# A change to a kernel

A Trainium2 kernel in raw Bass. Each change is traced through the code before it is run; then its result is given, and at the end why.

## The inputs

From the reference program:

~~~python
D_MODEL = 1024
BATCH = 1
SEQ = 512
DEPTH = 2
CHUNK = 64
HEAD_DIM = 64
ATTN_HEADS = 8
ATTN_KV_HEADS = 2
ATTN_GROUP = ATTN_HEADS // ATTN_KV_HEADS
WINDOW = 128
WINDOW_CHUNKS = WINDOW // CHUNK
HGRN_HEADS = 8
HGRN_K = 64
HGRN_V = 64
ATTN_WIDTH = ATTN_HEADS * HEAD_DIM
ATTN_KV_WIDTH = ATTN_KV_HEADS * HEAD_DIM
HGRN_KW = HGRN_HEADS * HGRN_K
HGRN_WIDTH = HGRN_HEADS * HGRN_V
MIX_WIDTH = ATTN_WIDTH + HGRN_WIDTH
IN_COLS = ATTN_WIDTH + 2 * ATTN_KV_WIDTH + 2 * HGRN_KW + 2 * HGRN_WIDTH
D_FF = 2816
REL_BUCKETS = 32
REL_MAX_DIST = 128
NORM_EPS = 1e-6
NEG_INF = -1e30
kernel_name = 'hymba_swa_sink_hgrn2_macaron_sandwich'
_drawn_inputs = setup_inputs
def setup_inputs(seed: int = 0) -> dict:
    key = jax.random.key(seed)
    ks = jax.random.split(key, 12)
    f32 = jnp.float32
    x = jax.random.normal(ks[0], (BATCH, SEQ, D_MODEL), f32)
    norm_gains = 1.0 + 0.05 * jax.random.normal(ks[1], (DEPTH, 6, D_MODEL), f32)
    w_ffn_in = jax.random.normal(ks[2], (DEPTH, 2, D_MODEL, 2 * D_FF), f32) * D_MODEL ** -0.5
    w_ffn_out = jax.random.normal(ks[3], (DEPTH, 2, D_FF, D_MODEL), f32) * D_FF ** -0.5
    w_in = jax.random.normal(ks[4], (DEPTH, D_MODEL, IN_COLS), f32) * D_MODEL ** -0.5
    w_out = jax.random.normal(ks[5], (DEPTH, MIX_WIDTH, D_MODEL), f32) * MIX_WIDTH ** -0.5
    attn_sinks = 0.5 * jax.random.normal(ks[6], (DEPTH, ATTN_HEADS), f32)
    attn_out_gain = 1.0 + 0.05 * jax.random.normal(ks[7], (DEPTH, ATTN_WIDTH), f32)
    rel_bias = 0.5 * jax.random.normal(ks[8], (REL_BUCKETS, ATTN_HEADS), f32)
    hgrn_lb_logits = 0.5 * jax.random.normal(ks[9], (DEPTH, HGRN_KW), f32)
    hgrn_norm_gain = 1.0 + 0.05 * jax.random.normal(ks[10], (DEPTH, HGRN_WIDTH), f32)
    return {'x': x, 'norm_gains': norm_gains, 'w_ffn_in': w_ffn_in, 'w_ffn_out': w_ffn_out,
            'w_in': w_in, 'w_out': w_out, 'attn_sinks': attn_sinks, 'attn_out_gain': attn_out_gain,
            'rel_bias': rel_bias, 'hgrn_lb_logits': hgrn_lb_logits, 'hgrn_norm_gain': hgrn_norm_gain}
def setup_inputs(seed=0):
    import zlib
    import numpy as np
    out = dict(_drawn_inputs(seed))
    spreads = {}
    factors = {'attn_sinks': 8.0}
    for name, (base, spread) in spreads.items():
        noise = np.random.default_rng([zlib.crc32(name.encode()), seed]).standard_normal(out[name].shape)
        drawn = base * np.exp(spread * noise) if base else spread * noise
        out[name] = __import__('jax').numpy.asarray(drawn.astype(out[name].dtype))
    for name, factor in factors.items():
        out[name] = (out[name] * factor).astype(out[name].dtype)
    return out
~~~

## The kernel

This version passes the check below. Parts that the changes do not touch are left out, as marked.

~~~python
from contextlib import ExitStack
import numpy as np
import concourse.bass as bass
from concourse import mybir
from concourse.alu_op_type import AluOpType as ALU
ACT = mybir.ActivationFunctionType
F32 = mybir.dt.float32
F32R = mybir.dt.float32r
U32 = mybir.dt.uint32
AX_X = mybir.AxisListType.X
P = 128
DEPTH, SEQ, D_MODEL, D_FF = 2, 512, 1024, 2816
HEADS, HEAD_DIM, CHUNK = 8, 64, 64
WINDOW = 2 * CHUNK
KT = D_MODEL // P
FT = D_FF // P
NT = HEADS // 2
# ... lines 18 to 30 left out
F, Q, QA, I = range(4)
RELS = WINDOW + CHUNK - 1
RAW_SLOTS, SPLIT_SLOTS, PROJ_BANKS, SQ_SLOTS = 4, 4, 4, 2
TILES = 8
CW = TILES * P
DOWN_CHUNKS = -(-FT // TILES)
FFN_IN, FFN_OUT = 2 * FT, KT * DOWN_CHUNKS
# ... lines 38 to 40 left out
C_KV = C_DOWN0 + FFN_OUT
C_GROUP0 = C_KV + KV_CHUNKS
C_GROUPS = C_GROUP0 + 4
C_OUT = C_GROUPS + 4 * NT
C_UP1 = C_OUT + KT
C_DOWN1 = C_UP1 + FFN_IN
LAYER_CHUNKS = C_DOWN1 + FFN_OUT
# ... lines 48 to 52 left out
J_GROUPS = J_GROUP0 + 4
J_OUT = J_GROUPS + 4 * NT
J_UP1 = J_OUT + KT
J_DOWN1 = J_UP1 + FFN_IN
LAYER_JOBS = J_DOWN1 + KT
# ... lines 58 to 75 stand in the diff
    rel = np.arange(RELS) - (WINDOW - 1)
# ... lines 77 to 89 left out
    return np.eye(P, dtype=np.uint32)
def build_program(nc, xT, stream, params, sinks, rel_bias, one_hot, masks, out):
    with ExitStack() as ctx:
        def sb(name, shape, dt=F32, scope=ctx):
            return scope.enter_context(nc.sbuf_tensor(name, shape, dt))
        def sem(name):
            return ctx.enter_context(nc.semaphore(name))
        X = sb("X", [P, KT, SEQ])
        HHI = sb("HHI", [P, KT, SEQ], F32R)
        HLO = sb("HLO", [P, KT, SEQ], F32R)
        RAW = sb("RAW", [P, RAW_SLOTS, CW])
        WHI = sb("WHI", [P, SPLIT_SLOTS, CW], F32R)
        WLO = sb("WLO", [P, SPLIT_SLOTS, CW], F32R)
        Y = sb("Y", [P, KT, SEQ])
        R = sb("R", [P, SEQ])
        RP = sb("RP", [P, SEQ])
        SS = sb("SS", [P, SEQ])
        SQ = sb("SQ", [P, SQ_SLOTS, SEQ])
        TMP = sb("TMP", [P, SEQ])
        UB = sb("UB", [P, SEQ])
        ones = sb("ones", [P, P])
# ... lines 111 to 125 stand in the diff
            ULO = sb("ULO", [P, FT, SEQ], F32R, ffn_scope)
        kT = sb("kT", [P, CHUNK + SEQ])
        vT = sb("vT", [P, CHUNK + SEQ])
        vwin = sb("vwin", [P, 8, P])
        SM = sb("SM", [P, 2 * HCHUNKS, P])
        S = sb("S", [P, 8 * WINDOW + 8])
        PT = sb("PT", [P, 8, P])
        PROJ = sb("PROJ", [P, 4, SEQ])
        GATE = sb("GATE", [P, 4, SEQ])
        KE = sb("KE", [P, SEQ])
        QE = sb("QE", [P, 2, SEQ])
        TREE_F = sb("TREE_F", [P, TREE[NLEV]])
        KHT = sb("KHT", [P, HCHUNKS, P])
        VTOK = sb("VTOK", [P, HCHUNKS, P])
        ST = sb("ST", [P, HCHUNKS - 1, HEAD_DIM])
# ... lines 141 to 144 left out
        SIGF, SIGNF, SIGQ, FG = (GATE[:, n, :] for n in range(4))
        bank = [ctx.enter_context(nc.psum_tensor(f"bank{n}", [P, SEQ], F32)) for n in range(4)]
# ... lines 147 to 149 left out
        rel_rows = SM[0:HEADS, :, :].rearrange("p a b -> p (a b)")[:, 0:RELS]
        oh_sb = PROJ[0:BUCKETS, 0, 0:RELS]
        rel_sb = small[0:BUCKETS, 0, :]
        w_dma = [sem(f"w_dma{n}") for n in range(RAW_SLOTS)]
        w_hi = sem("w_hi")
        w_split = sem("w_split")
        w_used = sem("w_used")
        proj_free = sem("proj_free")
        sq_done = sem("sq_done")
        sq_free = sem("sq_free")
        const_dma = sem("const_dma")
        mask_dma = sem("mask_dma")
        x_dma = [sem(f"x_dma{n}") for n in range(KT // 2)]
        const_ready = sem("const_ready")
        setup = sem("setup")
# ... lines 165 to 171 stand in the diff
        four_full = sem("four_full")
        half_full = sem("half_full")
        half_sq = sem("half_sq")
        half_sum = sem("half_sum")
        pre_sum = sem("pre_sum")
        pre_r = sem("pre_r")
        post_r = sem("post_r")
# ... lines 179 to 195 left out
        staged = sem("staged")
# ... lines 197 to 211 left out
        yh_r = sem("yh_r")
# ... lines 213 to 221 stand in the diff
            sp.dma_start(rel_sb, rel_bias).then_inc(const_dma, 16)
            sp.dma_start(oh_sb, one_hot).then_inc(const_dma, 16)
            sp.dma_start(par[:, :, 0:P_SINK], params).then_inc(const_dma, 16)
# ... lines 225 to 236 left out
            for half in range(2):
# ... lines 238 to 240 left out
                sp.dma_start(bias[half * 64:half * 64 + 64, :, :], src).then_inc(setup_dma, 16)
            with sp.Fori(1, DEPTH * LAYER_CHUNKS // RAW_SLOTS) as i:
# ... lines 243 to 252 stand in the diff
            pool.memset(ones[:], 1.0)
            pool.memset(block_ones[:], 0.0)
            pool.memset(ident[:], 0.0)
            pool.drain()
            for h in range(2):
                pool.memset(block_ones[64 * h:64 * h + 64, 64 * h:64 * h + 64], 1.0)
                pool.drain()
            pool.affine_select(out=ident[:], in_=ident[:], compare_op=ALU.not_equal, fill=1.0, base=0,
                               pattern=[[-1, P]], channel_multiplier=1)
# ... lines 262 to 296 stand in the diff
                for c in range(C_GROUP0, C_GROUPS + 2):
                    split_lo(L, c, cols=CW // 2 if c < C_GROUPS else CW)
                for t in range(NT):
# ... lines 300 to 302 left out
                    pool.tensor_tensor(RP[:], RP[:], SQ[:, 0, :], ALU.add).then_inc(sq_free, 1)
                    split_lo(L, C_GROUPS + 4 * t + 4)
                    split_lo(L, C_GROUPS + 4 * t + 5)
                for c in range(C_OUT + 2, C_UP1):
# ... lines 307 to 315 stand in the diff
                n = c % RAW_SLOTS
                assert per % RAW_SLOTS == 0
                act.wait_ge(w_dma[n], (L * (LAYER_CHUNKS // RAW_SLOTS) + i * (per // RAW_SLOTS) + (c // RAW_SLOTS + 1)) * 16)
                act.wait_ge(w_used, L * LAYER_CHUNKS + i * per + (c + 1))
                act.activation(WHI[:, n, 0:cols], RAW[:, n, 0:cols], ACT.Copy).then_inc(w_hi, 1)
            def square(L, q, src):
                act.wait_ge(sq_free, L * LAYER_SQ + (q + 1))
                act.activation(SQ[:, q % 2, :], src, ACT.Square).then_inc(sq_done, 1)
            def rsqrt_mean(dst, src, count):
# ... lines 325 to 363 stand in the diff
                            act.wait_ge(proj_free, L * LAYER_JOBS + i * 4 + (j0 + b + 1 + PROJ_BANKS))
                            act.wait_ge(sq_free, L * LAYER_SQ + i * 4 + (q + 1))
                            act.activation(SQ[:, q % 2, :], Y[:, i * 4 + b, :], ACT.Square).then_inc(sq_done, 1)
                body(0, False)
# ... lines 368 to 394 stand in the diff
                act.preload_act_table_set("natural_log_exp_and_others")
# ... lines 396 to 417 left out
            def mixer(L):
# ... lines 419 to 492 left out
                down(L, 1, C_OUT, J_OUT, 1, k_outer=True)
# ... lines 494 to 500 stand in the diff
        @block.tensor
        def _(pe):
            def chunk(L, c, tiles, hi, lo, b, i=0, per=0, h_sem=None, h_value=None,
                      ready=True, done=True, signal=w_used, w=None, rhs_w=None):
                slot = c % SPLIT_SLOTS
                assert per % SPLIT_SLOTS == 0
                if ready:
                    pe.wait_ge(w_split, L * LAYER_CHUNKS + i * per + (c + 1 + RAW_SLOTS))
                dst = bank[b][:] if w is None else bank[b][:, w]
                for at, k, first, last in tiles:
                    if h_sem is not None:
                        pe.wait_ge(h_sem, h_value + (k + 1))
                    lhs = slice(at * P, at * P + P)
                    rhs_hi, rhs_lo = (a[:, k, :] if rhs_w is None else a[:, k, rhs_w] for a in (hi, lo))
                    pe.matmul(dst, WHI[:, slot, lhs], rhs_hi, start=first, stop=False)
                    pe.matmul(dst, WHI[:, slot, lhs], rhs_lo, start=False, stop=False)
                    ins = pe.matmul(dst, WLO[:, slot, lhs], rhs_hi, start=False, stop=last)
                if done:
                    ins.then_inc(signal, 1)
# ... lines 520 to 537 stand in the diff
                pe.wait_ge(*squares)
# ... lines 539 to 589 stand in the diff
                        chunk(L, c0 + n, FULL, HHI, HLO, n, i, 4)
# ... lines 591 to 597 stand in the diff
                    ks = FULL[4 * (n % 2):4 * (n % 2) + 4]
# ... lines 599 to 605 left out
                for t in range(NT):
# ... lines 607 to 611 left out
                    def head_pairs(at, keys, moving):
                        for c in range(HCHUNKS):
                            for h in range(2):
                                rows = slice(64 * h, 64 * h + 64)
                                ins = pe.matmul(at(h, c), KE[rows, c * P:c * P + keys], moving(rows, c), start=True, stop=True)
                        ins.then_inc(lv_full, 1)
# ... lines 618 to 624 stand in the diff
                        m = HALVES[l]
# ... lines 626 to 631 left out
                            pe.wait_ge(ya_ready, it + 1)
# ... lines 633 to 639 stand in the diff
                            return pair[LEVEL_PAIR[l]][0:keys, first:first + P // 2].rearrange("p (b m) -> p b m", m=m)
                        def moving(rows, c):
# ... lines 642 to 648 stand in the diff
                            ins = pe.matmul(bank[4 + n // 4][rows, (n % 4) * P:(n % 4) * P + P],
# ... lines 650 to 704 left out
                    for c in range(HCHUNKS):
                        for h in range(2):
                            rows = slice(64 * h, 64 * h + 64)
# ... lines 708 to 714 stand in the diff
                            ins = pe.matmul(bank[6][rows, c * P:c * P + P], ST[rows, c - 1, :], QE[rows, t % 2, c * P:c * P + P],
                                            start=False, stop=c == HCHUNKS - 1)
# ... lines 717 to 727 stand in the diff
        @block.vector
        def _(dve):
# ... lines 730 to 737 left out
            def add_square(L, q, n):
                dve.drain()
                dve.wait_ge(sq_done, L * LAYER_SQ + (q + n + 1))
                sq = SQ[:, (q + n) % 2, :]
                if n == 0:
# ... lines 743 to 783 stand in the diff
                    take(L, c, Y[:, m, :], bank[m % 4][:], scale=False,
                         four=(2, m) if k_outer and m < 4 else None).then_inc(proj_free, 1)
                    add_square(L, Q_POST[s], m)
                dve.wait_ge(half_sq, L * 3 + (s + 1))
                dve.tensor_copy(Y[:, KT - 1, HALVES_OF[0]], bank[5][:, 0:HALF])
            def ffn(L, s):
                c0, j0, c1, j1 = ((C_UP0, J_UP0, C_DOWN0, J_DOWN0), None, (C_UP1, J_UP1, C_DOWN1, J_DOWN1))[s]
                pre(L, s)
                def body(i, first):
# ... lines 793 to 811 left out
            def mixer(L):
# ... lines 813 to 821 left out
                dve.wait_ge(setup_dma, 48)
# ... lines 823 to 829 stand in the diff
                    dve.tensor_tensor(TREE_F[:, 0:TREE[1]], pairs[:, :, 0], pairs[:, :, 1], ALU.mult)
                    dve.tensor_tensor(QE[:, t % 2, :], PROJ[:, Q, :], FG, ALU.mult)
# ... lines 832 to 845 stand in the diff
                    bias_t = bias[:, t:t + 1, :]
# ... lines 847 to 884 left out
                    def pick(l):
# ... lines 886 to 888 left out
                        dve.drain()
# ... lines 890 to 896 stand in the diff
                    widen(1)
# ... lines 898 to 923 left out
                def z_low(k):
                    dve.wait_ge(z_hi, L * KT + (k + 1))
                    dve.tensor_tensor(HLO[:, k, :], Y[:, k, :], HHI[:, k, :], ALU.subtract).then_inc(z_lo, 1)
# ... lines 927 to 950 stand in the diff
            dve.drain()
            dve.tensor_tensor(lbw[:, 0, :], par[:, 0, P_LB:P_LB + NT], top, ALU.subtract)
            dve.tensor_tensor(lbw[:, 1, :], par[:, 1, P_LB:P_LB + NT], top, ALU.subtract).then_inc(setup, 1)
            dve.wait_ge(setup_pe, 1)
            dve.tensor_copy(rel_rows, bank[0][0:HEADS, 0:RELS]).then_inc(setup, 1)
            dve.wait_ge(setup_act, 1)
            dve.tensor_tensor(lbw[:, 4, :], lbw[:, 2, :], lbw[:, 3, :], ALU.add)
            dve.drain()
            dve.reciprocal(lbw[:, 5, :], lbw[:, 4, :])
            dve.drain()
# ... lines 961 to 965 left out
            dve.drain()
# ... lines 967 to 1005 stand in the diff
# ... lines 1006 to 1018 left out
        order = [t + NT * half for t in range(NT) for half in range(2)]
        shape = w.shape
        w = w.reshape(shape[:axis] + (HEADS, HEAD_DIM) + shape[axis + 1:])
        return np.take(w, order, axis=axis).reshape(shape)
    width, kv = HEADS * HEAD_DIM, 2 * HEAD_DIM
    parts = []
# ... lines 1025 to 1081 left out
~~~

## The check

Each version is built for the chip and then run in the instruction-level simulator with its race detector on. The run must end, and the outputs must be finite and agree with the reference within bounds. A version can fail by a data race, a semaphore race, a deadlock, NaN or inf, wrong values, a read of memory that it has not written, or a refusal by the build. The simulator fills memory that was never written with NaN and refuses most reads of bytes that still belong to an earlier tile. The race detector takes semaphore waits and drains, with what follows from them, as order. Queue order serves between TensorE's matmuls and transposes, except in the row-tile case below; on another engine it does not order a compute instruction's write after an earlier compute instruction's read, whatever the distance. It also counts as data races, when nothing orders them, two engines on one PSUM bank and 32-partition quadrant, reads included; two matmuls from different row tiles of one tiling mode into one bank and quadrant; and two Pool instructions in which different Q7 cores both read or both write the same 16 partitions, the cores being counted from each operand's start partition. A wait on an engine's compute instruction covers its earlier compute instructions. Most reads of SBUF or PSUM bytes last written under another tensor's name are refused, padding included.

## Change 1, to the kernel above

~~~diff
--- before.py
+++ after.py
@@ -58,18 +58,24 @@
 HALF = SEQ // 2
 HALVES_OF = [slice(0, HALF), slice(HALF, SEQ)]
 SPLIT_TILES = 4
-LAST_SPLIT = 2
-EARLY_TILES = 3
+TOTAL_AFTER = 4
 INPUT_PARTS = [(k, w) for w in HALVES_OF for k in range(SPLIT_TILES)] + \
     [(k, slice(0, SEQ)) for k in range(SPLIT_TILES, KT)]
+FIRST_PARTS = [(k, slice(0, SEQ)) for k in range(KT)]
 XT = len(INPUT_PARTS)
-POOL_TILES = [3, 4, 5, 6]
-LAST_ORDER = [k for k in range(KT) if k not in POOL_TILES] + POOL_TILES
+BATCHES = [[0], [1, 2], [3], [4], [5, 6], [7], [8, 9], [10, 11]]
+LAST = 3 * DEPTH - 1
+def parts_of(g):
+    return INPUT_PARTS if g > 0 else FIRST_PARTS
+def x_part(g, p):
+    return (g - 1) * XT + p + 1
+def hi_part(g, p):
+    return (KT + (g - 1) * XT if g > 0 else 0) + p + 1
+POOL_TILES = [1, 3, 5, 7]
 Q_PRE = [0, 16, 36]
 Q_YA = 24
 Q_POST = [8, 28, 44]
 LAYER_SQ = 52
-POOL_SQ = 5
 P_GAIN, P_YA, P_YH, P_LB, P_SINK = 0, 6 * KT, 6 * KT + NT, 6 * KT + 2 * NT, 6 * KT + 3 * NT
 P_COLS = P_SINK + NT
 def t5_bucket_one_hot():
@@ -111,15 +117,12 @@
         block_ones = sb("block_ones", [P, P])
         ident = sb("ident", [P, P])
         par = sb("par", [P, DEPTH, P_COLS])
-        cur = sb("cur", [P, P_COLS])
         bias = sb("bias", [P, NT, WINDOW])
         mask_sb = sb("mask_sb", [P, NPICK * (P // 2) + P], U32)
         diag_sb = mask_sb[:, NPICK * (P // 2):]
         eps = sb("eps", [P, 1])
         lbw = sb("lbw", [P, 6, NT])
         lb_all = sb("lb_all", [P, DEPTH, 2 * NT])
-        lb = sb("lb", [P, 2 * NT])
-        out_gain = sb("out_gain", [P, KT])
         small = sb("small", [P, 3, 8])
         with ExitStack() as ffn_scope:
             UHI = sb("UHI", [P, FT, SEQ], F32R, ffn_scope)
@@ -165,7 +168,6 @@
         setup_act = sem("setup_act")
         setup_pe = sem("setup_pe")
         setup_dma = sem("setup_dma")
-        cur_ready = sem("cur_ready")
         x_ready = sem("x_ready")
         h_hi = sem("h_hi")
         h_lo = sem("h_lo")
@@ -213,9 +215,11 @@
         z_ready = sem("z_ready")
         z_hi = sem("z_hi")
         z_lo = sem("z_lo")
+        out_first = sem("out_first")
+        out_second = sem("out_second")
         last_scaled = sem("last_scaled")
+        pool_out = sem("pool_out")
         stored = sem("stored")
-        held = sem("held")
         block = ctx.enter_context(nc.Block())
         @block.sync
         def _(sp):
@@ -243,10 +247,14 @@
                 for n in range(RAW_SLOTS):
                     sp.wait_ge(w_split, i * RAW_SLOTS + (n + 1))
                     sp.dma_start(RAW[:, n, :], stream[i * RAW_SLOTS + n]).then_inc(w_dma[n], 16)
-            for n, k in enumerate(LAST_ORDER):
-                sp.wait_ge(x_ready, XT * (3 * DEPTH) + LAST_SPLIT + n + 1)
-                sp.dma_start(out[:, k, :], X[:, k, :]).then_inc(stored, 16)
-            sp.wait_ge(stored, 16 * KT)
+            for w, own, other in ((HALVES_OF[0], out_first, out_first), (HALVES_OF[1], out_second, pool_out)):
+                done = {own: 0, other: 0}
+                for k in range(KT):
+                    signal = other if own is not other and k in POOL_TILES else own
+                    done[signal] += 1
+                    sp.wait_ge(signal, done[signal])
+                    sp.dma_start(out[:, k, w], X[:, k, w]).then_inc(stored, 16)
+            sp.wait_ge(stored, 16 * 2 * KT)
         @block.gpsimd
         def _(pool):
             pool.memset(eps[:], NORM_EPS)
@@ -262,35 +270,32 @@
             pool.drain()
             pool.memset(small[:, 2, 0:1], 0.0).then_inc(w_split, RAW_SLOTS)
             pool.memset(small[:, 2, 1:2], 0.0).then_inc(w_used, SPLIT_SLOTS)
-            pool.memset(small[:, 2, 2:3], 0.0).then_inc(proj_free, PROJ_BANKS - 1)
-            pool.memset(small[:, 2, 6:7], 0.0).then_inc(post_r, 2)
+            pool.memset(small[:, 2, 2:3], 0.0).then_inc(proj_free, PROJ_BANKS)
             pool.memset(small[:, 2, 3:4], 0.0).then_inc(sq_free, SQ_SLOTS)
             pool.memset(small[:, 2, 5:6], 0.0).then_inc(yh_r, 1)
             pool.memset(small[:, 2, 4:5], 0.0).then_inc(const_ready, 1)
-            pool.memset(Y[:, KT // 2:, :], 0.0).then_inc(const_ready, 1)
             def split_lo(L, c, i=0, per=0, cols=CW):
                 n = c % RAW_SLOTS
                 pool.wait_ge(w_hi, L * LAYER_CHUNKS + i * per + (c + 1))
                 pool.tensor_tensor(WLO[:, n, 0:cols], RAW[:, n, 0:cols], WHI[:, n, 0:cols], ALU.subtract)\
                     .then_inc(w_split, 1)
             def pre(L, s, c0):
-                split_lo(L, c0)
-                split_lo(L, c0 + 1)
-                for k in range(1, POOL_SQ):
+                for n in range(3):
+                    split_lo(L, c0 + n)
+                for k in range(1, KT):
                     if k > 1:
                         pool.drain()
                     pool.wait_ge(sq_done, L * LAYER_SQ + (Q_PRE[s] + k + 1))
                     if k == 1:
                         pool.tensor_tensor(SS[:], SQ[:, 0, :], SQ[:, 1, :], ALU.add).then_inc(sq_free, 2)
+                        split_lo(L, c0 + 3)
                     else:
                         pool.tensor_tensor(SS[:], SS[:], SQ[:, k % 2, :], ALU.add).then_inc(sq_free, 1)
-                    if k in (2, 4):
-                        split_lo(L, c0 + k // 2 + 1)
             def split_rest(L, c0, c1):
                 with pool.Fori(0, (c1 - c0) // RAW_SLOTS) as i:
                     for n in range(RAW_SLOTS):
                         split_lo(L, c0 + n, i, RAW_SLOTS)
-            with pool.Fori(0, DEPTH) as L:
+            for L in range(DEPTH):
                 pre(L, 0, C_UP0)
                 split_rest(L, C_UP0 + 4, C_KV)
                 pre(L, 1, C_KV)
@@ -307,9 +312,10 @@
                     split_lo(L, c)
                 pre(L, 2, C_UP1)
                 split_rest(L, C_UP1 + 4, LAYER_CHUNKS)
-            pool.wait_ge(post_r, (3 * DEPTH + 1) * 2)
-            for k in POOL_TILES:
-                pool.tensor_tensor(Y[:, k, :], Y[:, k, :], RP[:], ALU.mult).then_inc(last_scaled, 1)
+            for n, k in enumerate(POOL_TILES):
+                pool.wait_ge(last_scaled, n + 1)
+                pool.tensor_tensor(X[:, k, HALVES_OF[1]], X[:, k, HALVES_OF[1]], Y[:, k, HALVES_OF[1]], ALU.add)\
+                    .then_inc(pool_out, 1)
         @block.scalar
         def _(act):
             def split_hi(L, c, i=0, per=0, cols=CW):
@@ -325,39 +331,65 @@
                 act.activation(dst, src, ACT.Ln, scale=1.0 / count, bias=eps[:, 0:1])
                 act.drain()
                 return act.activation(dst, dst, ACT.Exp, scale=-0.5)
-            def high(L, s, p):
-                k, w = INPUT_PARTS[p]
-                act.wait_ge(x_ready, (L * 3 + s) * XT + (p + 1))
+            def high(g, p):
+                k, w = parts_of(g)[p]
+                if g > 0:
+                    act.wait_ge(x_ready, x_part(g, p))
+                else:
+                    act.wait_ge(x_dma[k // 2], 16)
                 act.activation(HHI[:, k, w], X[:, k, w], ACT.Copy,
-                               scale=cur[:, P_GAIN + 2 * s * KT:][:, k:k + 1]).then_inc(h_hi, 1)
+                               scale=par[:, g // 3, P_GAIN + 2 * (g % 3) * KT:][:, k:k + 1]).then_inc(h_hi, 1)
             def pre(L, s, c0, cols=CW):
-                if s == 0:
+                g = L * 3 + s
+                sq = lambda k: square(L, Q_PRE[s] + k, X[:, k, :])
+                if g == 0:
                     split_hi(L, c0)
-                    act.wait_ge(cur_ready, L + 1)
-                    for p in range(2 * SPLIT_TILES):
-                        high(L, s, p)
-                        if p % 2 == 0 and p < 6:
-                            split_hi(L, c0 + p // 2 + 1)
-                squared = 0
-                for k in range(SPLIT_TILES, KT):
-                    high(L, s, k + SPLIT_TILES)
-                    for _ in range(min(3, k - squared)):
-                        square(L, Q_PRE[s] + squared, X[:, squared, :])
-                        squared += 1
-                    if k == SPLIT_TILES and s > 0:
-                        split_hi(L, c0 + 3)
-                square(L, Q_PRE[s] + KT - 1, X[:, KT - 1, :])
+                    act.wait_ge(const_dma, 16 * 5)
+                    high(g, 0)
+                    high(g, 1)
+                    split_hi(L, c0 + 1)
+                    sq(0)
+                    sq(1)
+                    high(g, 2)
+                    high(g, 3)
+                    split_hi(L, c0 + 2)
+                    sq(2)
+                    high(g, 4)
+                    high(g, 5)
+                    split_hi(L, c0 + 3)
+                    sq(3)
+                    high(g, 6)
+                    high(g, 7)
+                    sq(4)
+                else:
+                    high(g, 4)
+                    split_hi(L, c0 + 3)
+                    high(g, 5)
+                    sq(0)
+                    high(g, 6)
+                    sq(1)
+                    high(g, 7)
+                    high(g, 8)
+                    sq(2)
+                    high(g, 9)
+                    sq(3)
+                    high(g, 10)
+                    high(g, 11)
+                    sq(4)
+                for k in range(5, KT):
+                    sq(k)
                 split_hi(L, c0 + 4, cols=cols)
-                act.wait_ge(pre_sum, L * 3 + (s + 1))
+                act.wait_ge(pre_sum, g + 1)
                 rsqrt_mean(R[:], bank[4][:], D_MODEL).then_inc(pre_r, 1)
             def down(L, s, c0, j0, per, k_outer=False):
+                g = L * 3 + s
                 def body(i, last):
                     for b in range(4):
                         for n in range(per):
                             if k_outer and i == 0:
                                 if b == 0:
                                     split_hi(L, c0 + 5)
-                            elif not (last and b == 3 and n >= per - (1 if s < 2 else 2)):
+                            elif not (last and b == 3 and n >= per - (1 if g < LAST else 2)):
                                 split_hi(L, c0 + b * per + n + 2, i, 4 * per)
                         q = Q_POST[s] + b
                         if not (last and b == 3):
@@ -368,27 +400,21 @@
                 body(1, True)
                 q = Q_POST[s] + KT - 1
                 first, second = HALVES_OF
-                act.wait_ge(half_full, L * 3 + (s + 1))
+                act.wait_ge(half_full, g + 1)
                 act.wait_ge(sq_free, L * LAYER_SQ + (q + 1))
                 act.activation(SQ[:, q % 2, first], bank[5][:, 0:HALF], ACT.Square).then_inc(half_sq, 1)
-                act.wait_ge(half_sum, L * 3 + (s + 1))
-                rsqrt_mean(RP[:, first], bank[4][:, 0:HALF], D_MODEL).then_inc(post_r, 1)
-                if s < 2:
+                act.wait_ge(half_sum, g + 1)
+                rsqrt_mean(bank[7][:, first], bank[4][:, 0:HALF], D_MODEL).then_inc(post_r, 1)
+                if g < LAST:
+                    high(g + 1, 0)
                     split_hi(L, c0 + KT * per + 1)
-                    for p in range(EARLY_TILES if per > 1 else 1):
-                        high(L, s + 1, p)
-                        if p == 0:
-                            split_hi(L, c0 + KT * per + 2)
+                    for p in range(1, SPLIT_TILES):
+                        high(g + 1, p)
+                    split_hi(L, c0 + KT * per + 2)
                 act.wait_ge(w_used, L * LAYER_CHUNKS + (c0 + KT * per + SPLIT_SLOTS))
                 act.activation(SQ[:, q % 2, second], bank[6][:, 0:HALF], ACT.Square).then_inc(sq_done, 1)
-                if s < 2:
-                    for p in range(EARLY_TILES if per > 1 else 1, SPLIT_TILES):
-                        high(L, s + 1, p)
                 act.wait_ge(sq_free, L * LAYER_SQ + (q + 1 + SQ_SLOTS))
-                rsqrt_mean(RP[:, second], bank[7][:, 0:HALF], D_MODEL).then_inc(post_r, 1)
-                if s < 2:
-                    for p in range(SPLIT_TILES, 2 * SPLIT_TILES):
-                        high(L, s + 1, p)
+                rsqrt_mean(bank[7][:, second], bank[4][:, 0:HALF], D_MODEL).then_inc(post_r, 1)
             def ffn(L, s):
                 c0, j0, c1, j1 = ((C_UP0, J_UP0, C_DOWN0, J_DOWN0), None, (C_UP1, J_UP1, C_DOWN1, J_DOWN1))[s]
                 f = s // 2
@@ -494,7 +520,7 @@
             act.preload_act_table_set("natural_log_exp_and_others")
             act.wait_ge(setup, 1)
             act.activation(lbw[:, 2:4, :], lbw[:, 0:2, :], ACT.Exp).then_inc(setup_act, 1)
-            with act.Fori(0, DEPTH) as L:
+            for L in range(DEPTH):
                 ffn(L, 0)
                 mixer(L)
                 ffn(L, 2)
@@ -520,18 +546,25 @@
             def bank_free(L, j, i=0, per=0, back=PROJ_BANKS):
                 pe.wait_ge(proj_free, L * LAYER_JOBS + i * per + (j + 1 + PROJ_BANKS - back))
             FULL = [(k, k, k == 0, k == KT - 1) for k in range(KT)]
-            def four(L, c0, h_sem, h_value, parts, order=(0, 1, 2, 3), between=None):
+            def four(L, c0, hi_sem, hi_value, parts, lo_sem, lo_value, order=(0, 1, 2, 3), between=None):
                 for p, (k, w) in enumerate(parts):
-                    c = k // 2
-                    uses = [n for n, part in enumerate(parts) if part[0] // 2 == c]
-                    pe.wait_ge(h_sem, h_value + (p + 1))
-                    if p == uses[0]:
-                        pe.sem_inc(held)
+                    slot = (c0 + k // 2) % SPLIT_SLOTS
+                    pe.wait_ge(w_split, L * LAYER_CHUNKS + (c0 + k // 2 + 1 + RAW_SLOTS))
+                    pe.wait_ge(hi_sem, hi_value + (p + 1))
                     for j in order:
-                        end = k == KT - 1 and j != order[-1]
-                        chunk(L, c0 + c, [(k % 2 * 4 + j, k, p == 0, k == KT - 1)], HHI, HLO, j,
-                              ready=p == uses[0] and j == order[0], done=end or p == uses[-1] and j == order[-1],
-                              signal=four_full if end else w_used, w=w, rhs_w=w)
+                        lhs = slice((k % 2 * 4 + j) * P, (k % 2 * 4 + j + 1) * P)
+                        pe.matmul(bank[j][:, w], WHI[:, slot, lhs], HHI[:, k, w], start=p == 0, stop=False)
+                        pe.matmul(bank[j][:, w], WLO[:, slot, lhs], HHI[:, k, w], start=False, stop=False)
+                for k in range(KT):
+                    slot = (c0 + k // 2) % SPLIT_SLOTS
+                    pe.wait_ge(lo_sem, lo_value + (k + 1))
+                    for j in order:
+                        lhs = slice((k % 2 * 4 + j) * P, (k % 2 * 4 + j + 1) * P)
+                        ins = pe.matmul(bank[j][:], WHI[:, slot, lhs], HLO[:, k, :], start=False, stop=k == KT - 1)
+                        if k == KT - 1 and j != order[-1]:
+                            ins.then_inc(four_full, 1)
+                        elif k % 2 == 1 and j == order[-1]:
+                            ins.then_inc(w_used, 1)
                     if between is not None:
                         between(k)
             def total(src, b, squares, done, lhs=None):
@@ -539,51 +572,55 @@
                 pe.matmul(bank[b][:], (lhs or ones)[:], src, start=True, stop=True).then_inc(done, 1)
             def pre_total(L, s):
                 def at(k):
-                    if k == KT - 2:
+                    if k == TOTAL_AFTER:
                         total(SS[:], 4, (sq_free, L * LAYER_SQ + (Q_PRE[s] + KT + SQ_SLOTS)), pre_sum)
                 return at
             def down(L, s, c0, j0, width, hi, lo, h=None, k_outer=False):
+                g = L * 3 + s
                 per = -(-width // TILES)
-                for m in range(KT):
-                    b = m % 4
+                first, second = HALVES_OF
+                own = slice(0, HALF)
+                def tiles_of(n):
+                    return [(k - n * TILES, k, k == 0, k == width - 1) for k in range(n * TILES, min(width, (n + 1) * TILES))]
+                for m in range(KT - 1):
                     if k_outer and m < 4:
                         if m == 0:
                             bank_free(L, j0 + 3)
-                            four(L, c0, *h, [(k, slice(0, SEQ)) for k in range(KT)])
+                            four(L, c0, z_hi, L * KT, FIRST_PARTS, z_lo, L * KT)
                         continue
                     bank_free(L, j0 + m)
                     for n in range(per):
-                        tiles = [(k - n * TILES, k, k == 0, k == width - 1)
-                                 for k in range(n * TILES, min(width, (n + 1) * TILES))]
-                        c = c0 + m * per + n
-                        if m < KT - 1:
-                            first = h is not None and m == 0
-                            chunk(L, c, tiles, hi, lo, b, h_sem=h[0] if first else None, h_value=h[1] if first else None)
-                            continue
-                        first, second = HALVES_OF
-                        own = slice(0, HALF)
-                        chunk(L, c, tiles, hi, lo, 5, done=n == per - 1, signal=half_full, w=own, rhs_w=first)
-                pe.wait_ge(sq_free, L * LAYER_SQ + (Q_POST[s] + KT - 1 + SQ_SLOTS))
+                        wait = h is not None and m == 0
+                        chunk(L, c0 + m * per + n, tiles_of(n), hi, lo, m % 4,
+                              h_sem=h[0] if wait else None, h_value=h[1] if wait else None)
+                bank_free(L, j0 + KT - 1)
+                c_last = c0 + (KT - 1) * per
+                for n in range(per):
+                    chunk(L, c_last + n, tiles_of(n), hi, lo, 5, done=n == per - 1, signal=half_full, w=own, rhs_w=first)
+                q = Q_POST[s] + KT - 1
+                pe.wait_ge(sq_free, L * LAYER_SQ + (q + SQ_SLOTS))
                 pe.matmul(bank[4][:, own], ones[:], SS[:, first], start=True, stop=False)
-                pe.matmul(bank[7][:, own], ones[:], SS[:, second], start=True, stop=False)
                 for n in range(per):
-                    tiles = [(k - n * TILES, k, k == 0, k == width - 1)
-                             for k in range(n * TILES, min(width, (n + 1) * TILES))]
-                    c = c0 + (KT - 1) * per + n
+                    tiles = tiles_of(n)
                     if n == 0:
-                        chunk(L, c, tiles[:3], hi, lo, 6, ready=False, done=False, w=own, rhs_w=second)
-                        pe.wait_ge(half_sq, L * 3 + (s + 1))
-                        pe.matmul(bank[4][:, own], ones[:], SQ[:, (Q_POST[s] + KT - 1) % 2, first], start=False, stop=True)\
-                            .then_inc(half_sum, 1)
+                        chunk(L, c_last, tiles[:3], hi, lo, 6, ready=False, done=False, w=own, rhs_w=second)
+                        pe.wait_ge(half_sq, g + 1)
+                        pe.matmul(bank[4][:, own], ones[:], SQ[:, q % 2, first], start=False, stop=True).then_inc(half_sum, 1)
                         tiles = tiles[3:]
-                    chunk(L, c, tiles, hi, lo, 6, ready=False, w=own, rhs_w=second)
-                pe.wait_ge(sq_done, L * LAYER_SQ + (Q_POST[s] + KT))
-                pe.matmul(bank[7][:, 0:HALF], ones[:], SQ[:, (Q_POST[s] + KT - 1) % 2, HALVES_OF[1]], start=False, stop=True)\
-                    .then_inc(sq_free, 1)
+                    if n == per - 1 and per > 1:
+                        pe.wait_ge(post_r, 2 * g + 1)
+                        pe.matmul(bank[4][:, own], ones[:], SS[:, second], start=True, stop=False)
+                    chunk(L, c_last + n, tiles, hi, lo, 6, ready=False, w=own, rhs_w=second)
+                if per == 1:
+                    pe.wait_ge(post_r, 2 * g + 1)
+                    pe.matmul(bank[4][:, own], ones[:], SS[:, second], start=True, stop=False)
+                pe.wait_ge(sq_done, L * LAYER_SQ + (q + 1))
+                pe.matmul(bank[4][:, own], ones[:], SQ[:, q % 2, second], start=False, stop=True).then_inc(sq_free, 1)
             def ffn(L, s):
                 c0, j0, c1, j1 = ((C_UP0, J_UP0, C_DOWN0, J_DOWN0), None, (C_UP1, J_UP1, C_DOWN1, J_DOWN1))[s]
                 bank_free(L, j0 + 2)
-                four(L, c0, h_lo, (L * 3 + s) * XT, INPUT_PARTS, between=pre_total(L, s))
+                g = L * 3 + s
+                four(L, c0, h_hi, hi_part(g, -1), parts_of(g), h_lo, g * KT, between=pre_total(L, s))
                 with pe.Fori(1, FT // 2) as i:
                     for n in range(4):
                         bank_free(L, j0 + n, i, 4)
@@ -591,7 +628,8 @@
                 down(L, s, c1, j1, FT, UHI, ULO, (u_lo, (L * 2 + s // 2) * FT))
             def mixer(L):
                 bank_free(L, J_KV + 2)
-                four(L, C_KV, h_lo, (L * 3 + 1) * XT, INPUT_PARTS, (2, 3, 0, 1), pre_total(L, 1))
+                g = L * 3 + 1
+                four(L, C_KV, h_hi, hi_part(g, -1), parts_of(g), h_lo, g * KT, (2, 3, 0, 1), pre_total(L, 1))
                 for n in range(4):
                     if n % 2 == 0:
                         bank_free(L, J_KV + 1 + n // 2, back=1)
@@ -618,7 +656,6 @@
                     def diagonal():
                         pe.wait_ge(logit_read, it + 1)
                         pe.wait_ge(staged, it * STAGES + 1)
-                        pe.sem_inc(held)
                         head_pairs(lambda h, c: pair[0][:, h * SEQ + c * P:h * SEQ + c * P + P], P,
                                    lambda rows, c: PROJ[rows, Q, c * P:c * P + P])
                     def scores(l):
@@ -633,7 +670,6 @@
                         elif l == 6:
                             pe.wait_ge(lv_used, it * PICKS + 3)
                         pe.wait_ge(staged, it * STAGES + (l + 1))
-                        pe.sem_inc(held)
                         keys = P // 2 if l == NLEV - 1 else P
                         def at(h, c):
                             first = h * SEQ + c * P + l % 2 * (P // 2)
@@ -642,7 +678,6 @@
                             return QE[rows, t % 2, c * P:c * P + P].rearrange("p (b u m) -> p b u m", u=2, m=m)[:, :, 1, :]
                         head_pairs(at, keys, moving)
                     pe.wait_ge(proj_free, L * LAYER_JOBS + (J_GROUP0 + 4 * t + QA + 1 + PROJ_BANKS))
-                    pe.sem_inc(held)
                     for n in range(8):
                         for h in range(2):
                             rows = slice(64 * h, 64 * h + 64)
@@ -708,7 +743,6 @@
                             pe.matmul(bank[6][rows, c * P:c * P + P], VTOK[:, c, rows], SM[:, h * HCHUNKS + c, :],
                                       start=c == 0, stop=False)
                     pe.wait_ge(st_ready, it + 1)
-                    pe.sem_inc(held)
                     for c in range(1, HCHUNKS):
                         for h in range(2):
                             rows = slice(64 * h, 64 * h + 64)
@@ -717,11 +751,11 @@
                     ins.then_inc(o_full, 1)
                 total(YSQ[:], 7, (yh_sq, L * NT + NT), yh_sum, block_ones)
                 total(RP[:], 4, (sq_free, L * LAYER_SQ + (Q_YA + NT + SQ_SLOTS)), ya_sum)
-                down(L, 1, C_OUT, J_OUT, KT, HHI, HLO, (z_lo, L * 8), k_outer=True)
+                down(L, 1, C_OUT, J_OUT, KT, HHI, HLO, k_outer=True)
             pe.wait_ge(const_dma, 16 * 5)
             pe.matmul(bank[0][0:HEADS, 0:RELS], rel_sb, oh_sb, start=True, stop=True).then_inc(setup_pe, 1)
             pe.wait_ge(const_ready, 1)
-            with pe.Fori(0, DEPTH) as L:
+            for L in range(DEPTH):
                 ffn(L, 0)
                 mixer(L)
                 ffn(L, 2)
@@ -743,41 +777,34 @@
                     dve.tensor_copy(SS[:], sq).then_inc(sq_free, 1)
                 else:
                     dve.tensor_tensor(SS[:], SS[:], sq, ALU.add).then_inc(sq_free, 1)
-            def low(L, s, p):
-                gain = cur[:, P_GAIN + 2 * s * KT:]
-                k, w = INPUT_PARTS[p]
-                dve.wait_ge(h_hi, (L * 3 + s) * XT + (p + 1))
-                dve.scalar_tensor_tensor(out=HLO[:, k, w], in0=X[:, k, w], scalar=gain[:, k:k + 1],
-                                         in1=HHI[:, k, w], op0=ALU.mult, op1=ALU.subtract).then_inc(h_lo, 1)
-            def scaled(s, k, w=slice(0, SEQ)):
-                gain = cur[:, P_GAIN + (2 * s - 1) * KT:] if s > 0 else out_gain[:]
-                dve.scalar_tensor_tensor(out=Y[:, k, w], in0=Y[:, k, w], scalar=gain[:, k:k + 1],
-                                         in1=RP[:, w], op0=ALU.mult, op1=ALU.mult)
-            def residual(k, w=slice(0, SEQ)):
-                dve.tensor_tensor(X[:, k, w], X[:, k, w], Y[:, k, w], ALU.add).then_inc(x_ready, 1)
+            def scaled(g, p, dst, k, w):
+                gain = par[:, g // 3, P_GAIN + (2 * (g % 3) + 1) * KT + k:][:, 0:1]
+                return dve.scalar_tensor_tensor(out=dst, in0=Y[:, k, w], scalar=gain, in1=bank[7][:, w], op0=ALU.mult, op1=ALU.mult)
+            def temp(p):
+                return bank[5 + p % 2][:] if p >= 2 * SPLIT_TILES else bank[5][:, p % 2 * HALF:p % 2 * HALF + HALF]
             def take_last():
                 dve.tensor_copy(Y[:, KT - 1, HALVES_OF[1]], bank[6][:, 0:HALF]).then_inc(proj_free, 1)
             def pre(L, s):
-                for p, (k, w) in enumerate(INPUT_PARTS):
-                    if p == SPLIT_TILES:
-                        low(L, s, p - 1)
-                    if p % SPLIT_TILES == 0 and p <= SPLIT_TILES:
-                        dve.wait_ge(post_r, (L * 3 + s) * 2 + (p // SPLIT_TILES + 1))
-                    scaled(s, k, w)
+                g = L * 3 + s
+                parts = parts_of(g)
+                for batch in BATCHES if g > 0 else []:
+                    if batch[0] in (0, SPLIT_TILES):
+                        dve.wait_ge(post_r, 2 * (g - 1) + batch[0] // SPLIT_TILES + 1)
+                    for p in batch:
+                        scaled(g - 1, p, temp(p), *parts[p])
                     dve.drain()
-                    if p not in (0, SPLIT_TILES):
-                        low(L, s, p - 1)
-                    if s == 0 and k % 2 == 0 and p != SPLIT_TILES:
-                        dve.wait_ge(x_dma[k // 2], 16)
-                    residual(k, w)
-                    if p == 2 * SPLIT_TILES - 1:
+                    for p in batch:
+                        k, w = parts[p]
+                        dve.tensor_tensor(X[:, k, w], X[:, k, w], temp(p), ALU.add).then_inc(x_ready, 1)
+                    if batch[-1] == 2 * SPLIT_TILES - 1:
                         take_last()
-                low(L, s, XT - 1)
-                dve.wait_ge(sq_free, L * LAYER_SQ + (Q_PRE[s] + POOL_SQ + SQ_SLOTS))
-                dve.sem_inc(held)
-                for k in range(POOL_SQ, KT):
-                    add_square(L, Q_PRE[s], k)
-                dve.wait_ge(pre_r, L * 3 + (s + 1))
+                gain = par[:, L, P_GAIN + 2 * s * KT:]
+                for k in range(KT):
+                    p = max(p for p, part in enumerate(parts) if part[0] == k)
+                    dve.wait_ge(h_hi, hi_part(g, p))
+                    dve.scalar_tensor_tensor(out=HLO[:, k, :], in0=X[:, k, :], scalar=gain[:, k:k + 1],
+                                             in1=HHI[:, k, :], op0=ALU.mult, op1=ALU.subtract).then_inc(h_lo, 1)
+                dve.wait_ge(pre_r, g + 1)
             def down(L, s, c0, j0, per, k_outer=False):
                 for m in range(KT - 1):
                     c = c0 + 3 if k_outer and m < 4 else c0 + m * per + per - 1
@@ -823,7 +850,7 @@
                 dve.wait_ge(mask_dma, 16)
                 def inputs(t):
                     dve.wait_ge(sig_ready, L * NT + (t + 1))
-                    dve.tensor_scalar(FG, SIGF, lb[:, NT + t:NT + t + 1], lb[:, t:t + 1], ALU.mult, ALU.add)
+                    dve.tensor_scalar(FG, SIGF, lb_all[:, L, NT + t:NT + t + 1], lb_all[:, L, t:t + 1], ALU.mult, ALU.add)
                     dve.tensor_tensor(PROJ[:, Q, :], PROJ[:, Q, :], SIGQ, ALU.mult)
                     dve.drain()
                     pairs = FG.rearrange("p (b u) -> p b u", u=2)
@@ -832,14 +859,14 @@
                 def keys(t):
                     if t > 0:
                         dve.wait_ge(kht_full, L * NT + t)
-                    dve.tensor_scalar(KE[:], SIGNF, lb[:, NT + t:NT + t + 1], None, ALU.mult).then_inc(staged, 1)
+                    dve.tensor_scalar(KE[:], SIGNF, lb_all[:, L, NT + t:NT + t + 1], None, ALU.mult).then_inc(staged, 1)
                 inputs(0)
                 keys(0)
                 for n in (QA, I):
                     take(L, C_GROUP0 + n, PROJ[:, n, :], bank[n][:]).then_inc(proj_free, 1)
                 for t in range(NT):
                     it = L * NT + t
-                    sink = cur[:, P_SINK + t:P_SINK + t + 1]
+                    sink = par[:, L, P_SINK + t:P_SINK + t + 1]
                     def next_take(n):
                         take(L, C_GROUPS + 4 * t + n, PROJ[:, n, :], bank[n][:]).then_inc(proj_free, 1)
                     dve.wait_ge(qk_full, it + 1)
@@ -890,7 +917,6 @@
                         dst = SM[:].rearrange("p n (b u m) -> p n b u m", u=2, m=m)[:, :, :, 1, :]
                         return dve.copy_predicated(dst, mask.unsqueeze(1).to_broadcast([P, 2 * HCHUNKS, 64 // m, m]), src)
                     dve.wait_ge(lv_full, it * (NLEV + 1) + 1)
-                    dve.sem_inc(held)
                     dve.copy_predicated(SM[:], diag_sb.unsqueeze(1).to_broadcast([P, 2 * HCHUNKS, P]),
                                         pair[0][:].rearrange("p (n q) -> p n q", n=2 * HCHUNKS)).then_inc(lv_used, 1)
                     widen(0)
@@ -927,24 +953,19 @@
                 dve.wait_ge(ya_r, L + 1)
                 for k in range(KT):
                     if k < NT:
-                        dve.scalar_tensor_tensor(out=Y[:, k, :], in0=Y[:, k, :], scalar=cur[:, P_YA + k:P_YA + k + 1],
+                        dve.scalar_tensor_tensor(out=Y[:, k, :], in0=Y[:, k, :], scalar=par[:, L, P_YA + k:P_YA + k + 1],
                                                  in1=RP[:], op0=ALU.mult, op1=ALU.mult).then_inc(z_ready, 1)
                     else:
                         n = k - NT
-                        dve.scalar_tensor_tensor(out=Y[:, k, :], in0=Y[:, k, :], scalar=cur[:, P_YH + n:P_YH + n + 1],
+                        dve.scalar_tensor_tensor(out=Y[:, k, :], in0=Y[:, k, :], scalar=par[:, L, P_YH + n:P_YH + n + 1],
                                                  in1=YR[:, n, :], op0=ALU.mult, op1=ALU.mult)
                         dve.wait_ge(g_sig, L * NT + (n + 1))
                         dve.tensor_tensor(PROJ[:, n, :], PROJ[:, n, :], GATE[:, n, :], ALU.mult)
                         dve.drain()
                         dve.tensor_tensor(Y[:, k, :], Y[:, k, :], PROJ[:, n, :], ALU.mult).then_inc(z_ready, 1)
-                    if k > 0:
-                        z_low(k - 1)
-                z_low(KT - 1)
+                for k in range(KT):
+                    z_low(k)
                 down(L, 1, C_OUT, J_OUT, 1, k_outer=True)
-            dve.memset(Y[:, 0:KT // 2, :], 0.0)
-            dve.memset(RP[:], 0.0)
-            dve.memset(bank[6][:, 0:HALF], 0.0)
-            dve.memset(out_gain[:], 0.0)
             dve.wait_ge(const_dma, 16 * 5)
             top = lbw[:, 4, :]
             dve.tensor_tensor(top, par[:, 0, P_LB:P_LB + NT], par[:, 1, P_LB:P_LB + NT], ALU.max)
@@ -967,39 +988,29 @@
             dve.tensor_tensor(lb_all[:, 1, 0:NT], lbw[:, 1, :], lbw[:, 0, :], ALU.subtract)
             dve.drain()
             dve.tensor_scalar(lb_all[:, :, NT:], lb_all[:, :, 0:NT], -1.0, 1.0, ALU.mult, ALU.add)
-            dve.wait_ge(const_ready, 2)
+            for s in (0, 2):
+                g = par[:, :, P_GAIN + (2 * s + 1) * KT:P_GAIN + (2 * s + 2) * KT]
+                dve.tensor_scalar(g, g, 0.5, None, ALU.mult)
+            dve.wait_ge(const_ready, 1)
             dve.drain()
-            with dve.Fori(0, DEPTH) as L:
-                dve.tensor_copy(cur[:], par[:, bass.ds(L, 1), :].rearrange("p a n -> p (a n)"))
-                dve.tensor_copy(lb[:], lb_all[:, bass.ds(L, 1), :].rearrange("p a n -> p (a n)"))
-                dve.drain()
-                for s in (0, 2):
-                    g = cur[:, P_GAIN + (2 * s + 1) * KT:P_GAIN + (2 * s + 2) * KT]
-                    ins = dve.tensor_scalar(g, g, 0.5, None, ALU.mult)
-                ins.then_inc(cur_ready, 1)
+            for L in range(DEPTH):
                 ffn(L, 0)
                 mixer(L)
                 ffn(L, 2)
-                dve.tensor_copy(out_gain[:], cur[:, P_GAIN + 5 * KT:P_GAIN + 6 * KT])
+            first, second = HALVES_OF
+            dve.wait_ge(post_r, 2 * LAST + 1)
+            for k in range(KT):
+                scaled(LAST, k, temp(k % 2), k, first)
                 dve.drain()
-            for n, w in enumerate(HALVES_OF):
-                dve.wait_ge(post_r, 3 * DEPTH * 2 + n + 1)
-                if n == 1:
-                    take_last()
-                for k in range(LAST_SPLIT):
-                    scaled(0, k, w)
+                dve.tensor_tensor(X[:, k, first], X[:, k, first], temp(k % 2), ALU.add).then_inc(out_first, 1)
+            dve.wait_ge(post_r, 2 * LAST + 2)
+            take_last()
+            dve.drain()
+            for k in range(0, KT, 2):
+                scaled(LAST, 0, temp(0), k, second)
+                scaled(LAST, 1, Y[:, k + 1, second], k + 1, second).then_inc(last_scaled, 1)
                 dve.drain()
-                for k in range(LAST_SPLIT):
-                    residual(k, w)
-            for k in LAST_ORDER[LAST_SPLIT:]:
-                if k in POOL_TILES:
-                    dve.wait_ge(last_scaled, POOL_TILES.index(k) + 1)
-                    dve.scalar_tensor_tensor(out=X[:, k, :], in0=Y[:, k, :], scalar=out_gain[:, k:k + 1],
-                                             in1=X[:, k, :], op0=ALU.mult, op1=ALU.add).then_inc(x_ready, 1)
-                else:
-                    scaled(0, k)
-                    dve.drain()
-                    residual(k)
+                dve.tensor_tensor(X[:, k, second], X[:, k, second], temp(0), ALU.add).then_inc(out_second, 1)
 ACT_WIDTH = HEADS * HEAD_DIM
 def weight_stream(w_ffn_in, w_ffn_out, w_in, w_out):
     def columns(w):
~~~

### Trace

1. The hunks in order:
   - Constants: `BATCHES`, `parts_of`, `x_part`, `hi_part`; `POOL_TILES` becomes odd tiles; `POOL_SQ` goes.
   - SBUF: `cur`, `lb`, `out_gain` removed. Semaphores: `cur_ready`, `held` removed; `out_first`, `out_second`, `pool_out` added.
   - Sync: output goes out by halves, 16 transfers counted on `stored`.
   - Pool: `proj_free` seeded with 4, `post_r` no longer seeded; all `pre` squares summed on Pool; Python layer loop; final `X += Y` on odd tiles.
   - Scalar: `high` by `g`, gain from `par`; the post norm goes to `bank[7]` halves instead of `RP`, always read from `bank[4]`.
   - Tensor: `four` does a high pass, then a low pass; both halves of the post total go to bank 4.
   - Vector: `scaled` reads `bank[7]`, writes `temp(p)` in banks 5 and 6; `pre` runs in batches; new ending.

2. New PSUM operands. `scaled` has `in0=Y` (SBUF) and `in1=bank[7]`, one PSUM tensor input. The residual takes X and `temp(p)`, again one. The writes are fp32. The Trainium skill's PSUM page allows at most one PSUM tensor input to a VectorE instruction and 4-byte writes. Pool's new add uses X and Y, both SBUF. These operands are legal.

3. Does layer 0, `g=0`, get through its `pre`? ACT issues `split_hi` for c0, c0+1 and c0+2 before `sq(2)`. `sq(2)` waits `sq_free >= 3`; the seed is 2, so it needs Pool's first add, which comes after three `split_lo`. Those three need only c0 to c0+2, already issued. PE waits `h_hi` 1 to 8, raised by `high(0, p)` after `x_dma`. PE's low pass at k=4 waits `sq_free >= 10`: seed 2 plus 8 Pool releases. ACT's `split_hi(c0+4)` waits on the first `w_used`, given in the low pass at k=1, which needs `h_lo >= 2`; DVE gives that from `h_hi` alone. No cycle there.

4. Counts. `bank_free(L, j0+2)` in layer 0 asks `proj_free >= 3` against the seed 4. At a later ffn it asks j0+3, meaning j0-1 real jobs; the missing one is `take_last`, whose data lie in bank 6, so banks 0 to 3 are free. `post_r` counts two per `g` from 0, and DVE waits `2*(g-1)+1` and `+2`. The numbers agree.

5. Can ACT's second-half write of `bank[7]` meet DVE's first-half reads, for `g < LAST`? ACT runs `high(g+1, p)` for p 0 to 3 before it. `high(g+1, 3)` waits `x_ready >= x_part(g+1, 3)`, given by the residual of part 3, after the scaled reads of parts 0 to 3. Part 4 onward waits the second `post_r`. Closed for these phases by the wait in `high`.

6. The same question for `g == LAST = 5`. The block `if g < LAST:` holds the only `high` calls, so they are skipped. ACT then runs `act.wait_ge(w_used, ...)`, the second square, `act.wait_ge(sq_free, ...)` and `rsqrt_mean(bank[7][:, second], bank[4][:, 0:HALF])`. On DVE, after `dve.wait_ge(post_r, 2 * LAST + 1)`, eight `scaled(LAST, k, temp(k % 2), k, first)` read `bank[7][:, 0:256]`.
   Is there any path from those reads to ACT's write? The awaited `sq_free` increment comes from PE's last matmul, which waits `post_r` and `sq_done`; neither depends on `out_first`. `out_first` is awaited by sync alone. So ACT writes bank 7 while DVE reads it, on all 128 partitions, unordered. The PSUM page says two engines in one bank and quadrant collide even at disjoint columns, and the check counts that as a data race. The finding stands.

7. Does anything fail earlier? DVE's `pre` at `g=1`, batch `[0]`: `scaled` writes `temp(0) = bank[5][:, 0:256]`, a drain, then the residual reads `temp(0)`. Batch `[1, 2]` follows: `scaled` of part 1 writes `bank[5][:, 256:512]`, and part 2 writes `temp(2) = bank[5][:, 0:256]`, the bytes the residual of part 0 reads. The drain comes only after both. No wait stands between, because `batch[0]` is 1, neither 0 nor 4. This is a write after a read on the vector queue with queue order only, which the check does not take as order. A race in the first post phase.

8. Other trips of the same loop. Batch `[3]` writes `bank[5][:, 256:512]`, read by the residual of part 1 just before, with no drain. Batch `[4]` has `wait_ge(post_r, 2*(g-1)+2)` in front; part 4 writes columns 0:256, last read by the residual of part 2 before batch `[3]`'s drain, so that one closes. Batch `[8, 9]`: part 8 writes all of bank 5, just read by the residual of part 7; part 9 writes all of bank 6, just read by `take_last()`, which stands after the batch's drain. Both are open. Batch `[10, 11]` repeats this against parts 8 and 9.

9. At the entry of `pre`, `down` ends with `dve.tensor_copy(Y[:, KT - 1, HALVES_OF[0]], bank[5][:, 0:HALF])`, and `scaled` of part 0 writes those columns after only `wait_ge(post_r, ...)`. That chain runs over `half_sq`, `half_sum` and ACT, none of it after the copy. Whether a drain stands in the left-out tail of `ffn` cannot be told; step 7 does not need it.

10. The ending. `scaled(LAST, k, temp(k % 2), ...)` alternates halves with a drain each trip: tile 2's write to `temp(0)` comes after tile 1's drain, which covers tile 0's residual. Closed. In the second-half loop `temp(0)` is rewritten at k=2 straight after the residual of k=0 read it, with no drain: open again. Pool's add waits `last_scaled`, so its Y is complete; its X bytes are odd tiles in the second half, which DVE does not write in that loop. Closed.

11. Bank 4. PE's `start=True` on the second half waits `post_r >= 2*g+1`, so ACT's read of the first half is over. Banks 5 and 6 are next written by PE after the full low pass, which waits `h_lo` raised after all residuals. Both close.

12. Weighing: no deadlock, refusal or unwritten read appears in the printed lines. The first fault met is the undrained rewrite of `bank[5]` by part 2 of batch `[1, 2]` at `g=1` (step 7), present on every schedule; the bank 7 collision at `g=5` (step 6) is independent of it. Both are data races, so the forecast is that the race detector stops this version.

Verdict before the run: it fails with a data race (chance of passing: 4 in 100).

### Result

The version failed with a data race.

~~~text
PsumBankConflict: PSUM bank conflict (core 0): PE WRITE(bank0) and the earlier DVE READ(bank0) both use PSUM bank 0, partitions 0-31, and nothing orders them: the earlier instruction is DVE instruction #4 and engine PE is only synchronized with DVE instructions through #3.
Prior Instruction I-9039 : DVE TensorCopy wait:S[setup_pe]>=1 out=[dt.float32@SM_set:[[1024, 8], [1, 191]]] in=[dt.float32@bank0_set:[[512, 8], [1, 191]]]  update:S[setup]++1
Current Instruction I-2208 :  PE Matmult wait:S[h_hi]>=1 out=[dt.float32@bank0_set:[[512, 128], [1, 512]]] in=[dt.float32r@HHI_set:[[4096, 128], [1, 512]], dt.float32r@WHI_set:[[4096, 128], [1, 128]]] start_tensor_calc=True stop_tensor_calc=False tile_size=(128, 128) tile_position=(0, 0) 
~~~

## Trying a fix

PE's `tensor_copy` counterpart is the fault: PE's first high-pass matmul (I-2208, waiting `h_hi >= 1`) overwrites `bank0` while DVE instruction #4 (I-9039) may still copy `bank[0]` into `rel_rows`. The old `four` waited `h_lo`, raised by DVE after that copy. Now ACT raises `h_hi` after `const_dma`, `x_dma` and only `setup >= 1`; the copy is the second `setup` increment. The seeded `proj_free` adds no order. PE needs `setup >= 2` before the layers, once. The same slip, PSUM rewritten before its reads are ordered, stands in the trace: steps 7 to 9 (`temp` batches), step 10 (last loop) and step 6 (`bank[7]` at `LAST`). Drains cure the vector rewrites; `out_first >= KT` orders ACT's last write.

~~~diff
--- before.py
+++ after.py
@@ -415,4 +415,6 @@
                 act.activation(SQ[:, q % 2, second], bank[6][:, 0:HALF], ACT.Square).then_inc(sq_done, 1)
                 act.wait_ge(sq_free, L * LAYER_SQ + (q + 1 + SQ_SLOTS))
+                if g == LAST:
+                    act.wait_ge(out_first, KT)
                 rsqrt_mean(bank[7][:, second], bank[4][:, 0:HALF], D_MODEL).then_inc(post_r, 1)
             def ffn(L, s):
@@ -756,4 +758,5 @@
             pe.matmul(bank[0][0:HEADS, 0:RELS], rel_sb, oh_sb, start=True, stop=True).then_inc(setup_pe, 1)
             pe.wait_ge(const_ready, 1)
+            pe.wait_ge(setup, 2)
             for L in range(DEPTH):
                 ffn(L, 0)
@@ -789,4 +792,5 @@
                 parts = parts_of(g)
                 for batch in BATCHES if g > 0 else []:
+                    dve.drain()
                     if batch[0] in (0, SPLIT_TILES):
                         dve.wait_ge(post_r, 2 * (g - 1) + batch[0] // SPLIT_TILES + 1)
@@ -999,4 +1003,5 @@
                 ffn(L, 2)
             first, second = HALVES_OF
+            dve.drain()
             dve.wait_ge(post_r, 2 * LAST + 1)
             for k in range(KT):
@@ -1008,4 +1013,5 @@
             dve.drain()
             for k in range(0, KT, 2):
+                dve.drain()
                 scaled(LAST, 0, temp(0), k, second)
                 scaled(LAST, 1, Y[:, k + 1, second], k + 1, second).then_inc(last_scaled, 1)
~~~

The second `setup` increment completes the bank 0 copy and needs only PE's earlier `setup_pe`, so PE's new wait ends. The drains order each rewrite of `temp` after its reads. `out_first` reaches 8 from the first-half loop, which needs only the first `post_r` of `LAST`, so ACT's wait makes no cycle. No memory is added. The remaining risk is a hidden ordering fault that rests on left-out mixer lines; it weighs moderately. Chance of passing: 75 in 100.

The patched version passed the check.

The run confirms the patch as a whole; it was not run on a chip. The patch cures the fault, but the drains at batch `[4]` and at `k=0` are more than needed. ACT's last norm no longer overlaps DVE's first-half ending. "PE's `tensor_copy` counterpart": the copy is DVE's. Step 6 rewrites no read bytes: the second half is disjoint from the bytes read, and the fault there is two engines on one bank and quadrant. Step 9 needs left-out lines only for the passage out of `ffn`. No run tested those hunks alone.

## Why change 1 failed

The deciding rule is the check's and the Trainium skill's PSUM page's: two engines on one bank and quadrant need an order. Before the change, DVE's own queue gave it: each `h_lo` that PE awaited came after the setup copy. On a chip an overlap raises a collision and can spoil the bias rows; whether timing produces one was not run.

The trace in hindsight. The forecast was right by a wrong cause: steps 7 and 6 decided it, and `bank[0]` in the setup was never examined.

Step 12, "The first fault met is the undrained rewrite of `bank[5]`", is false: `bank[0]` at `g=0` precedes it. Step 3, "DVE gives that from `h_hi` alone", is false: DVE's queue first passes `setup_pe`, `setup_act` and `const_ready`, with the copy among them.

Steps 6, 7, 8 and the second-half loop of step 10 recount correctly; the first run stopped before them. In the patched version a wait on `out_first` and the added drains order them. Step 9 left its case open because the tail of `ffn` is left out. The passage from `mixer` to `ffn(L, 2)` is printed in full: `down` ends with the copy out of `bank[5]`, and `pre` then rewrites those columns after only the wait on `post_r`, so the rewrite is open there. The drain at the head of each batch orders it in the patched version; whether the tail of `ffn` held a drain already, the pass does not settle.

To carry over. When a wait moves from one engine's semaphore to another's, list everything the old wait also covered, including setup reads of the PSUM banks that the waiting engine writes first.
